# A change to a kernel

A Trainium2 kernel in raw Bass for eight cores. Each change is traced through the code before it is run; then its result is given, and at the end why.

## The inputs

From the reference program:

~~~python
D_MODEL = 1024
BATCH = 8
SEQ = 4096
DEPTH = 2
N_A = DEPTH // 2
N_B = DEPTH - N_A
CONV_WIDTH = 3
N_HEADS = 16
HEAD_DIM = D_MODEL // N_HEADS
D_FF = -(-8 * D_MODEL // (3 * 256)) * 256
Q_BLOCK = 128
N_MOD = 6
LN_EPS = 1e-5
DEEPNORM_ALPHA = (2.0 * DEPTH) ** 0.25
DEEPNORM_BETA = (8.0 * DEPTH) ** -0.25
def setup_inputs(seed: int = 0) -> dict:
    key = jax.random.key(seed)
    ks = jax.random.split(key, 24)
    D, F, H = D_MODEL, D_FF, N_HEADS
    nrm = lambda k, shape, scale: jax.random.normal(k, shape, jnp.float32) * scale
    return {
        "x": nrm(ks[0], (BATCH, SEQ, D), 1.0),
        "c": nrm(ks[1], (BATCH, D), 1.0),
        "w_ada": nrm(ks[2], (DEPTH, D, N_MOD * D), 0.5 * D ** -0.5),
        "b_ada": nrm(ks[3], (DEPTH, N_MOD * D), 0.02),
        "conv_w_in": nrm(ks[4], (N_A, D, 3 * D), D ** -0.5),
        "conv_w": nrm(ks[5], (N_A, CONV_WIDTH, D), CONV_WIDTH ** -0.5),
        "conv_w_out": nrm(ks[6], (N_A, D, D), DEEPNORM_BETA * D ** -0.5),
        "w_ada_kv": nrm(ks[7], (D, 2 * D), 0.5 * D ** -0.5),
        "b_ada_kv": nrm(ks[8], (2 * D,), 0.02),
        "w_k": nrm(ks[9], (D, D), D ** -0.5),
        "w_v": nrm(ks[10], (D, D), DEEPNORM_BETA * D ** -0.5),
        "w_f": nrm(ks[11], (D, H), D ** -0.5),
        "b_f": jax.random.uniform(ks[12], (H,), jnp.float32, 1.0, 5.0),
        "attn_w_q": nrm(ks[13], (N_B, D, D), D ** -0.5),
        "attn_w_o": nrm(ks[14], (N_B, D, D), DEEPNORM_BETA * D ** -0.5),
        "ffn_w_gate": nrm(ks[15], (DEPTH, D, F), D ** -0.5),
        "ffn_w_up": nrm(ks[16], (DEPTH, D, F), D ** -0.5),
        "ffn_w_down": nrm(ks[17], (DEPTH, F, D), DEEPNORM_BETA * F ** -0.5),
        "ln1_g": 1.0 + nrm(ks[18], (DEPTH, D), 0.02),
        "ln1_b": nrm(ks[19], (DEPTH, D), 0.02),
        "ln2_g": 1.0 + nrm(ks[20], (DEPTH, D), 0.02),
        "ln2_b": nrm(ks[21], (DEPTH, D), 0.02),
    }
~~~

## The kernel

This version passes the check below. Parts that the changes do not touch are left out, as marked.

~~~python
import numpy as np
import concourse.bass as bass
import concourse.mybir as mybir
from concourse.bass_utils import run_bass_kernel_spmd
F32 = mybir.dt.float32
BF16 = mybir.dt.bfloat16
AF = mybir.ActivationFunctionType
ALU = mybir.AluOpType
D = 1024
S = 4096
NH = 16
DFF = 2816
NFC = DFF // 128
TT = 512
NT = S // TT
KC = D // 128
# ... lines 17 to 32 left out
def build():
    nc = bass.Bass("TRN2", target_bir_lowering=False)
    pe, act, dve, pool, sp = nc.tensor, nc.scalar, nc.vector, nc.gpsimd, nc.sync
    sem = nc.alloc_semaphore
    A = nc.alloc_sbuf_tensor
    now = [0]
    def din(name, shape, dt=F32):
        return nc.dram_tensor(name, shape, dt, kind="ExternalInput").ap()
    x = din("x", [S, D])
    cT = din("cT", [128, 8])
    w_ada = din("w_ada", [2, D, 6 * D])
    b_all = din("b_all", [128, 112])
    w_ada_kv = din("w_ada_kv", [D, 2 * D])
    conv_w_in = din("conv_w_in", [D, 3 * D])
    convw = din("convw", [128, 24])
    conv_w_out = din("conv_w_out", [D, D])
    w_k = din("w_k", [D, D])
    w_v = din("w_v", [D, D])
    w_f = din("w_f", [D, NH])
    b_f = din("b_f", [NH, 1])
    w_q = din("w_q", [D, D])
    w_o = din("w_o", [D, D])
    w_gate = din("w_gate", [2, D, DFF])
    w_up = din("w_up", [2, D, DFF])
    w_down = din("w_down", [2, DFF, D])
    lnv = din("lnv", [128, 64])
    ident_in = din("ident", [128, 128])
    mask_in = din("trimask", [128, 512])
    out = nc.dram_tensor("out", [S, D], F32, kind="ExternalOutput").ap()
    AXS = [nc.dram_tensor("axs%d" % i, [NT, 128, KC * TT], F32).ap() for i in range(3)]
# ... lines 63 to 69 stand in the diff
    identb = A("identb", [128, 128], BF16)
    onesb = A("onesb", [128, 128], BF16)
    maskb = A("maskb", [128, 128], BF16)
    modT = A("modT", [128, 112], F32)
    bT = A("bT", [128, 112], F32)
    lnvt = A("lnvt", [128, 64], F32)
    cvw = A("cvw", [128, 24], F32)
    cin = A("cin", [128, 8], F32)
    cact = A("cact", [128, 8], F32)
    nbf = A("nbf", [NH, 1], F32)
    epsc = A("epsc", [128, 1], F32)
    onec = A("onec", [128, 1], F32)
    Wf = A("Wf", [128, KC, NH], BF16)
    pv = A("pv", [128, NV * 8], F32)
    carry = A("carry", [128, KC, 2], F32)
    CAR = A("CAR", [NH, 1], F32)
    arena0 = (nc.sbuf_base + 31) // 32 * 32
    def at(name, kb, shape, dt):
        return nc.alloc_sbuf_tensor_at(name, shape, dt, offset=arena0 + int(kb * 1024))
    def mvec(l, v):
        return modT[:, l * 48 + v * 8: l * 48 + v * 8 + 8]
# ... lines 91 to 96 left out
    def flat(t):
        return t[:, :, :].rearrange("p a b -> p (a b)")
# ... lines 99 to 136 left out
        dve.tensor_scalar(out=pvec(i), in0=src, scalar1=s, scalar2=None, op0=ALU.mult).then_inc(pv_s, 1)
        npv[0] += 1
    def pv_one_plus(i, src, s):
        dve.tensor_scalar(out=pvec(i), in0=src, scalar1=1.0, scalar2=s, op0=ALU.add, op1=ALU.mult).then_inc(pv_s, 1)
        npv[0] += 1
    def pv_second_norm(l):
        b = 1 + 5 * l
        pv_one_plus(b + 4, mvec(l, 4), 1.0)
        dve.wait_ge(pv_s, npv[0])
        dve.tensor_tensor(out=pvec(b + 2), in0=lvec(0, l), in1=pvec(b + 4), op=ALU.mult).then_inc(pv_s, 1)
        dve.tensor_tensor(out=pvec(b + 3), in0=lvec(1, l), in1=pvec(b + 4), op=ALU.mult).then_inc(pv_s, 1)
        npv[0] += 2
        dve.wait_ge(pv_s, npv[0])
        dve.tensor_tensor(out=pvec(b + 3), in0=pvec(b + 3), in1=mvec(l, 3), op=ALU.add).then_inc(pv_s, 1)
        npv[0] += 1
    c_a_out = [sem("c_aout%d" % i) for i in range(3)]
    c_h_out = sem("c_hout")
    ada_ev = sem("ada_ev")
    m_in = sem("m_in")
    wf_in = sem("wf_in")
# ... lines 157 to 163 stand in the diff
    def load_first_values(h):
        sp.dma_start(out=VB0[h % 6][:, :, :], in_=VSd[h, :, 0:TT // 128, :]).then_inc(kv0_in[h % 6], 16)
    Wq = at("Wq", 28, [128, KC, D], BF16)
    Wo = at("Wo", 144, [128, KC, D], BF16)
    def stage_conv():
        acc = [at("acc%d" % i, 4 * i, [128, 1024], F32) for i in range(2)]
        stg = [at("mstg%d" % i, 8 + 4 * i, [128, 1024], F32) for i in range(5)]
        Win = at("Win", 28, [128, 2, 3, KC, 512], BF16)
        Wout = at("Wout", 76, [128, KC, D], BF16)
        XT = at("XT", 92, [128, 4, D], F32)
        H = at("H", 108, [128, KC, TT], BF16)
        H2 = at("H2", 116, [128, KC, TT], BF16)
        Z = at("Z", 124, [128, KC, TT], BF16)
        U = [at("U%d" % i, 132 + 2.125 * i, [128, TT + 2], F32) for i in range(2)]
        VSb = [at("VSb%d" % i, 136.25 + 2 * i, [128, TT], F32) for i in range(2)]
        CV = [at("CV%d" % i, 140.25 + 2 * i, [128, TT], F32) for i in range(2)]
        AXs = [at("AX%d" % i, (162, 178, 146)[i], [128, KC, TT], F32) for i in range(3)]
        RB = at("RB", 194, [128, KC, TT], BF16)
        RS = at("RS", 202, [128, TT], F32)
        c_in = sem("c_in")
# ... lines 184 to 189 left out
        xT = sem("xT")
# ... lines 191 to 205 left out
        lno = sem("c_lno")
# ... lines 207 to 237 left out
        def load_x(t):
            if t > 0:
                sp.wait_ge(xT, 8 * t)
            sp.dma_start(out=XT[:, :, :], in_=x[t * TT:(t + 1) * TT, :].rearrange("(s p) d -> p s d", p=128)
                         ).then_inc(x_in, 16)
        def store(t):
            sp.wait_ge(lno, 8 * t + 8)
            sp.dma_start(out=AXS[0][t], in_=flat(AXs[t % 3])).then_inc(c_a_out[t % 3], 16)
            sp.dma_start(out=HS[0][t], in_=flat(H2)).then_inc(c_h_out, 16)
# ... lines 247 to 252 left out
            load_x(1)
            wait_w(sp, ("Win", 2, 0))
            for i in range(16, 28):
                load_ada(i)
            load_x(2)
            for i in range(28, NADA):
                load_ada(i)
            for t in range(2, NT):
                store(t - 2)
                if t + 1 < NT:
                    load_x(t + 1)
        def pool_prog():
            pool.dma_start(out=maskb[:, :], in_=mask_in[:, 0:128]).then_inc(m_in, 16)
            pool.dma_start(out=Wf[:, :, :], in_=w_f.rearrange("(kc p) n -> p kc n", p=128)).then_inc(wf_in, 16)
            pool.wait_ge(ada_acc, 11)
            for i, (n0, n) in enumerate(((0, 256), (256, 256), (512, 512))):
                for part in PARTS:
                    load_w(("Win", i, part), Win[:, n0 // 512, part, :, n0 % 512:n0 % 512 + n],
                           conv_w_in[:, part * D + n0:part * D + n0 + n].rearrange("(kc p) n -> p kc n", p=128))
            load_mat("Wout", Wout, conv_w_out)
# ... lines 273 to 283 stand in the diff
                if n == 9:
                    pool.wait_ge(yc, 8 * NT)
                load_gate_up(0, n)
            pool.wait_ge(c_a_out[1], 16 * 3)
            for n in range(8, 11):
                load_down(0, n)
        def pe_transposes(t, ch):
            if ch == 0:
                pe.wait_ge(x_in, 16 * (t + 1))
            pe_wait_bank(("cx", t, ch))
            for s_ in range(4):
                ins = pe.transpose(rbank(("cx", t, ch))[:, s_ * 128:(s_ + 1) * 128],
                                   XT[:, s_, ch * 128:(ch + 1) * 128], ident[:, :])
            ins.then_inc(xT, 1)
        def pe_ada(v):
            pe.wait_ge(ada_acc, 8 * v + 8)
            if v > 0:
                pe.wait_ge(ada_ev, v)
            if v == 5:
                pe.wait_ge(lnr, 1)
# ... lines 304 to 373 left out
        def act_transposed(t, ch):
# ... lines 375 to 377 left out
            act.wait_ge(xT, 8 * t + ch + 1)
# ... lines 379 to 394 left out
        def act_affine(t, m):
# ... lines 396 to 402 left out
            act.activation(out=ax[:, m, :], in_=ax[:, m, :], func=AF.Identity,
                           scale=aG[:, m:m + 1], bias=aB[:, m:m + 1]).then_inc(lno, 1)
# ... lines 405 to 574 left out
        def sp_next():
            sp.wait_ge(bcv, 24 * NT)
            sp.wait_ge(xT, 8 * NT)
# ... lines 578 to 604 left out
    def load_down(l, n):
        load_w(("dn", l, n), Wd[l][n // 4][:, 2 * n % 8:2 * n % 8 + 2, :],
               w_down[l][n * 256:(n + 1) * 256, :].rearrange("(f p) n -> p f n", p=128))
# ... lines 608 to 612 left out
    def stage_ffn(l, ax_in, h_in, ax_dst, gvec, aG, aB, final, before):
# ... lines 614 to 616 left out
        AX = at(q + "AX", (162, 160)[l], [128, KC, TT], F32)
# ... lines 618 to 629 left out
        a_ld = fsem("a_ld")
# ... lines 631 to 643 left out
        lno = fsem("lno")
        a_out = fsem("aout")
# ... lines 646 to 699 left out
        def pe_front(t):
            h = Hs[t % 2]
            pe.wait_ge(h_ld[t % 2], 16 * ((T0 + t) // 2 + 1))
            for f in range(NFC):
                for k in range(2):
# ... lines 705 to 708 left out
                    if t == 0 and final and f == 2 and k == 0:
                        pe.wait_ge(ot_s, NT * NH)
# ... lines 711 to 735 left out
        def pe_back(t):
# ... lines 737 to 760 left out
            if final:
                for n in range(8):
                    s_, half = n // 2, n % 2
                    if n < 2:
                        pe.wait_ge(lno, 8 * (T0 + t) + 4 + 4 * half)
                    pe_wait_bank(("fo", t, n))
                    for k in range(4):
                        ins = pe.transpose(rbank(("fo", t, n))[:, k * 128:(k + 1) * 128],
                                           AX[:, half * 4 + k, s_ * 128:(s_ + 1) * 128], ident[:, :])
# ... lines 770 to 780 left out
        def act_back(t):
            yield
            yield
            for m in range(KC):
                if t == NT - 1:
                    act.wait_ge(cen, 8 * (T0 + t) + m + 1)
                    act.activation(out=Hs[t % 2][:, m, :], in_=AX[:, m, :], func=AF.Square).then_inc(sq_s, 1)
# ... lines 788 to 798 left out
            for m in range(KC):
                act.wait_ge(nrm, 8 * (T0 + t) + m + 1)
                act.activation(out=AX[:, m, :], in_=AX[:, m, :], func=AF.Identity,
                               scale=aG[:, m:m + 1], bias=aB[:, m:m + 1]).then_inc(lno, 1)
# ... lines 803 to 860 left out
        def dve_down(t):
            a0 = A0[t]
            dve.wait_ge(a_ld, 16 * (T0 + t + 1))
            for m in range(KC):
                dve.wait_ge(yc, 8 * (T0 + t) + m + 1)
                dve.scalar_tensor_tensor(out=AX[:, m, :], in0=rbank(("fd", l, t, m))[:, :], scalar=gvec[:, m:m + 1],
                                         in1=AX[:, m, :], op0=ALU.mult, op1=ALU.add).then_inc(y_used, 1)
                if m > 0:
# ... lines 869 to 871 left out
                    dve.tensor_tensor(out=RS[:, :], in0=AX[:, 0, :] if m == 1 else RS[:, :], in1=AX[:, m, :],
                                      op=ALU.add).then_inc(acc_s, 1)
            dve_two_terms(RS, Hs[t % 2], 0, a0 + 7)
        def dve_back(t):
# ... lines 876 to 879 left out
            for m in range(KC):
                dve.scalar_tensor_tensor(out=AX[:, m, :], in0=banks[6][:, :], scalar=-1.0 / D, in1=AX[:, m, :],
# ... lines 882 to 888 left out
                dve.tensor_tensor(out=RS[:, :] if m == 0 else SQ[:, :], in0=AX[:, m, :], in1=AX[:, m, :],
# ... lines 890 to 899 left out
            for m in range(KC):
                dve.tensor_tensor(out=AX[:, m, :], in0=AX[:, m, :], in1=RS[:, :], op=ALU.mult).then_inc(nrm, 1)
# ... lines 902 to 913 left out
        def load_h(t):
            if t >= 2:
                sp.wait_ge(var_s, T0 + t - 1)
            sp.dma_start(out=flat(Hs[t % 2]), in_=h_in[t]).then_inc(h_ld[t % 2], 16)
        def store(t):
            sp.wait_ge(lno, 8 * (T0 + t) + 8)
            sp.dma_start(out=ax_dst[t], in_=flat(AX)).then_inc(a_out, 16)
# ... lines 921 to 936 left out
        def sp_prog():
# ... lines 938 to 941 left out
            sp.dma_start(out=flat(AX), in_=ax_in[0]).then_inc(a_ld, 16)
# ... lines 943 to 945 left out
            for t in range(1, NT):
                if t + 1 < NT:
                    load_h(t + 1)
                if not final:
                    store(t - 1)
                    sp.wait_ge(a_out, 16 * t)
                else:
                    sp.wait_ge(oT, 8 * t)
                sp.dma_start(out=flat(AX), in_=ax_in[t]).then_inc(a_ld, 16)
# ... lines 955 to 963 left out
            dve_down(t)
        if final:
            for back in (pe_back, act_back, dve_back):
                for _ in back(NT - 1):
                    pass
            return None
        def sp_next():
            sp.wait_ge(up_s, NFC * NT)
            sp.wait_ge(a_out, 16 * 2)
            yield
            sp.wait_ge(yc, KC * NT)
            yield
            store(NT - 1)
            sp.wait_ge(a_out, 16 * NT)
            yield
        return (lambda: pe_back(NT - 1)), (lambda: act_back(NT - 1)), (lambda: dve_back(NT - 1)), sp_next, up_s, yc
    def stage_kv(before):
        Wk = at("Wk", 44, [128, KC, D], BF16)
        Wv = at("Wv", 60, [128, KC, D], BF16)
        AXs = [at("AXk%d" % i, (0, 92)[i], [128, KC, TT], F32) for i in range(2)]
# ... lines 984 to 990 stand in the diff
        ONE16 = at("ONE16", 192, [NH, TT], F32)
        FB4 = at("FB4", 24, [NH, 4, TT], BF16)
        up_done, down_done = before[4], before[5]
        a_ld = [sem("k_ald%d" % i) for i in range(2)]
        hk_act = sem("hk_act")
        hk_dve = sem("hk_dve")
        hq_act = sem("hq_act")
        hq_dve = sem("hq_dve")
        hq_out = [sem("hq_out%d" % i) for i in range(2)]
        f_s = sem("k_f")
        lf_s = sem("k_lf")
        nf_s = sem("k_nf")
        fb_s = sem("k_fb")
        fb_out = sem("k_fbout")
        k_s = sem("k_k")
        kev_act = sem("k_kev_act")
        kev_dve = sem("k_kev_dve")
        k_out = [sem("k_kout%d" % i) for i in range(2)]
# ... lines 1009 to 1015 stand in the diff
        qA, qB = pvec(13), mvec(1, 0)
        KS4 = KSd[:, 0:64, :].rearrange("(pr a) d t -> a d pr t", a=2)
        VS4 = VSd.rearrange("h p j c -> p h j c")
        for c in range(NT):
            take(("kf", c))
            for pr in range(KC):
                take(("kk", c, pr))
            for n in range(8):
                take(("kv", c, n))
        def free_k(c, pr):
            n = 8 * c + pr
            pe.wait_ge((kev_act, kev_dve)[n % 2], n // 2 + 1)
        def free_v(c, n):
            n = 8 * c + n
            pe.wait_ge((vev_act, vev_dve)[n % 2], n // 2 + 1)
        freed["kf"] = lambda c: pe.wait_ge(lf_s, 2 * c + 1)
        freed["kk"] = free_k
        freed["kv"] = free_v
        def pe_tile(c):
            HKV = HKVs[c % 2]
# ... lines 1036 to 1040 left out
            for kc in range(KC):
                ins = pe.matmul(rbank(("kf", c))[0:NH, :], Wf[:, kc, :], HKV[:, kc, :], start=(kc == 0), stop=(kc == KC - 1))
# ... lines 1043 to 1065 left out
        def act_hkv(c):
            AX, HKV = AXs[c % 2], HKVs[c % 2]
            act.wait_ge(a_ld[c % 2], 16 * (c // 2 + 1))
            if c >= 2:
                act.wait_ge(v_s, 8 * (c - 1))
            for ch in range(0, KC, 1 if c == 0 else 2):
                act.activation(out=HKV[:, ch, :], in_=AX[:, ch, :], func=AF.Identity,
# ... lines 1073 to 1078 left out
                               scale=qA[:, ch:ch + 1], bias=qB[:, ch:ch + 1]).then_inc(hq_act, 1)
        def act_tile(c):
            act.wait_ge(f_s, c + 1)
            if c > 0:
                act.wait_ge(nf_s, c)
            act.activation(out=LF[:, :], in_=rbank(("kf", c))[0:NH, :], func=AF.Exp, scale=-1.0,
                           bias=nbf[:, 0:1]).then_inc(lf_s, 1)
            act.wait_ge(lf_s, 2 * c + 1)
            act.activation(out=LF[:, :], in_=LF[:, :], func=AF.Ln, bias=1.0).then_inc(lf_s, 1)
            act_hq(c)
            yield
            if c >= 2:
                act.wait_ge(k_out[c % 2], 32 * (c // 2))
            for pr in range(0, KC, 2):
                act.wait_ge(k_s, 8 * c + pr + 1)
                act.activation(out=KTs[c % 2][:, pr, :], in_=rbank(("kk", c, pr))[:, :],
                               func=AF.Copy).then_inc(kev_act, 1)
                yield
                yield
            if c + 1 < NT:
                act_hkv(c + 1)
# ... lines 1100 to 1110 stand in the diff
                yield
        def dve_hkv(c):
            AX, HKV = AXs[c % 2], HKVs[c % 2]
            dve.wait_ge(a_ld[c % 2], 16 * (c // 2 + 1))
            if c >= 2:
                dve.wait_ge(v_s, 8 * (c - 1))
            for ch in range(1, KC, 2):
                dve.tensor_scalar(out=HKV[:, ch, :], in0=AX[:, ch, :], scalar1=kvA[:, ch:ch + 1],
                                  scalar2=kvB[:, ch:ch + 1], op0=ALU.mult, op1=ALU.add).then_inc(hk_dve, 1)
        def dve_hq(c):
            dve.wait_ge(a_ld[c % 2], 16 * (c // 2 + 1))
            if c == 0:
                dve.wait_ge(f_s, 1)
            if c >= 2:
                dve.wait_ge(hq_out[c % 2], 16 * (c // 2))
            for ch in range(1, KC, 2):
                dve.tensor_scalar(out=HQs[c % 2][:, ch, :], in0=AXs[c % 2][:, ch, :], scalar1=qA[:, ch:ch + 1],
                                  scalar2=qB[:, ch:ch + 1], op0=ALU.mult, op1=ALU.add).then_inc(hq_dve, 1)
        def dve_gate(c):
            dve.wait_ge(lf_s, 2 * c + 2)
# ... lines 1131 to 1147 left out
            dve.tensor_copy(out=FB4[:, 3, :], in_=NR[:, :]).then_inc(fb_s, 1)
        def dve_tile(c):
            if c == 0:
                dve.memset(ONE16[:, :], 1.0).then_inc(init_s, 1)
                dve.memset(CAR[:, :], 0.0).then_inc(init_s, 1)
                dve.memset(FB4[:, 0, :], -1.0).then_inc(init_s, 1)
            dve_hq(c)
            yield
            dve_gate(c)
            if c >= 2:
                dve.wait_ge(k_out[c % 2], 32 * (c // 2))
            for pr in range(1, KC, 2):
                yield
                yield
                dve.wait_ge(k_s, 8 * c + pr + 1)
                dve.tensor_copy(out=KTs[c % 2][:, pr, :], in_=rbank(("kk", c, pr))[:, :]).then_inc(kev_dve, 1)
            if c + 1 < NT:
                dve_hkv(c + 1)
            for n in range(1, 8, 2):
                yield
# ... lines 1168 to 1178 stand in the diff
            load_mat("Wk", Wk, w_k)
# ... lines 1180 to 1187 stand in the diff
                pool.wait_ge(hq_dve, 4 * c + 4)
                pool.dma_start(out=HQd[c], in_=flat(HQs[c % 2])).then_inc(hq_out[c % 2], 16)
                pool.wait_ge(fb_s, 5 * c + 5)
                pool.dma_start(out=KSd[:, 64:68, c * TT:(c + 1) * TT], in_=FB4[:, :, :]).then_inc(fb_out, 16)
            for q in range(4):
                wait_w(pool, ("Wq", q))
                wait_w(pool, ("Wo", q))
            pool.wait_ge(fb_out, 16 * NT)
            for i in range(2):
                pool.wait_ge(hq_out[i], 16 * (NT // 2))
        def sp_prog():
            ends = before[3]()
            for c in range(2):
                next(ends)
                sp.dma_start(out=flat(AXs[c]), in_=AXS[1][c]).then_inc(a_ld[c], 16)
            for c in range(NT):
                if c == 2:
                    next(ends)
                if c == NT - 1:
                    sp.wait_ge(hk_act, 4 * c + 4)
                    sp.wait_ge(hk_dve, 4 * c - 4)
                    sp.wait_ge(hq_act, 4 * c)
# ... lines 1210 to 1217 stand in the diff
                    sp.wait_ge(hk_act, 4 * c + 8)
                    sp.wait_ge(hk_dve, 4 * c)
                    sp.wait_ge(hq_act, 4 * c + 4)
                    sp.wait_ge(hq_dve, 4 * c + 4)
                    sp.dma_start(out=flat(AXs[c % 2]), in_=AXS[1][c + 2]).then_inc(a_ld[c % 2], 16)
                sp.wait_ge(kev_act, 4 * c + 4)
                sp.wait_ge(kev_dve, 4 * c + 4)
                for a in range(2):
                    sp.dma_start(out=KS4[a, :, :, c * TT:(c + 1) * TT],
                                 in_=KTs[c % 2][a * 64:(a + 1) * 64, :, :]).then_inc(k_out[c % 2], 16)
                if c == NT - 1:
                    sp.wait_ge(k_s, 8 * NT)
                    for h in range(6):
                        load_first_values(h)
                for s_ in range(4):
# ... lines 1233 to 1243 stand in the diff
            for c in range(NT):
                yield from tile(c)
        weave(all_tiles(pe_tile), halved(before[0]()), 1, now)
        act_hkv(0)
        weave(all_tiles(act_tile), halved(before[1]()), 1, now)
        weave(all_tiles(dve_tile), halved(before[2]()), 1, now)
        return v_s, v_out, fb_out, k_out, hq_out, hk_act, hk_dve, vev_act, vev_dve
    def stage_attn(v_done, v_stored, f_stored, k_stored, hq_stored, hk_act, hk_dve, vev_act, vev_dve):
        ax_stored = fsem("aout")
        AX = at("AXa", 160, [128, KC, TT], F32)
        HQs = [at("HQ%d" % i, 16 * i, [128, KC, TT], BF16) for i in range(2)]
        QTs = [at("QT%d" % i, (92, 116)[i], [68, NH, TT], BF16) for i in range(2)]
# ... lines 1256 to 1268 stand in the diff
        q_s = sem("a_q")
        q_ev = sem("a_qev")
        s_s = sem("a_s")
        exp_s = sem("a_exp")
        pv_s = sem("a_pv")
        rl_s = sem("a_rl")
        tr_s = sem("a_tr")
        ot_ev = sem("a_otev")
        y_used = sem("a_y")
        rb_r = sem("a_rb")
        mean_s = sem("a_mean")
        mn_s = sem("a_mn")
        q_act = sem("a_qact")
        sq_s = sem("a_sq")
        h4_s = sem("a_h4")
        kv_in = [sem("kvin%d" % i) for i in range(3)]
        kvh_in = [sem("kvhin%d" % i) for i in range(6)]
        HALF = range(NH, 4 * NH)
        cen = sem("a_cen")
        var_s = sem("a_var")
# ... lines 1289 to 1295 stand in the diff
        base = [0]
        for c in range(NT):
            base.append(base[-1] + NH * NG[c])
        STEP = [1, 1, 1] + [2] * (NT - 3)
        def until(p):
            while now[0] < p:
                yield
        def group(c, k):
            if k < 2 * c:
                return [(2 * k, 0, 0), (2 * k + 1, 0, TT)]
            if k == 2 * c:
                return [(4 * c, 0, 0), (4 * c + 1, 128, TT), (4 * c + 3, 384, TT + 384)]
            return [(4 * c + 2, 256, 0)]
        def width(c, k):
            return 2 * TT if k <= 2 * c else 256
        VALUE, TURN = 2, 5
        def heads(g):
            if g < NH:
                return KB0[g % 6], VB0[g % 6], kv0_in[g % 6], 32 * (g // 6 + 1)
            if g in HALF:
                s = (g - NH) % 6
                return (KB[s // 2][:, s % 2 * (S // 2):(s % 2 + 1) * (S // 2)],
                        VB[s // 2][:, s % 2 * (S // 256):(s % 2 + 1) * (S // 256), :], kvh_in[s], 32 * ((g - NH) // 6 + 1))
            s = (g - 4 * NH) % 3
            return KB[s], VB[s], kv_in[s], 32 * ((g - 4 * NH) // 3 + 1)
        def reader_before(g):
            if g < NH:
                return g - 6
            if g in HALF:
                return g - 6 if g - 6 in HALF else -1
            if g < 4 * NH + 3:
                return max(b for b in HALF if (b - NH) % 6 // 2 == g - 4 * NH)
            return g - 3
        def locate(i):
            c = max(k for k in range(NT) if base[k] <= i)
            return c, (i - base[c]) // NG[c], (i - base[c]) % NG[c]
        def ends_head(i):
            c, h, k = locate(i)
            return k == NG[c] - 1
        def ends_pair(i):
            return ends_head(i) and locate(i)[1] % 2 == 1
        C0 = [8 * min(c, 2) + 16 * max(c - 2, 0) for c in range(NT)]
        def at_slot(c, s):
            return base[c] + 1 + s * (NH * NG[c] - 4) // 144
        def at_q(c, k):
            if c == 0:
                return 4 + k * (NH * NG[0] - 6) // 64
            return at_slot(c, k if k < 32 else 72 + k if k < 48 else 80 + k)
        def at_y(c, k):
# ... lines 1345 to 1351 stand in the diff
        for c in range(NT):
            for pr in range(KC):
                i = base[c] + (2 * pr + 2) * NG[c] - 1 + TURN
                uses.append((i, -1, ("tr", c, pr), (i, -1)))
                if c + 1 < NT:
                    uses.append((at_q(c, 8 * pr), 0, ("q", c + 1, pr), (at_q(c, 8 * pr + 7), 0)))
            end = base[NT] + 100 if c + 1 == NT else 0
            for m in range(KC):
                uses.append((end + at_y(c, 8 * m), 1, ("y", c, m), (end + at_y(c, 8 * m + 7), 1)))
            uses.append((end + at_y(c, 64), 2, ("mean", c, 0), (end + at_y(c, 71) + 1, 1)))
            uses.append((end + at_y(c, 72), 3, ("var", c, 0), (end + at_y(c, 79), 1)))
        uses.sort(key=lambda u: u[0:2])
        last = [((-300, 0), None), ((-200, 0), None)]
        side, used_by = {}, {}
        for u in uses:
            b = min((b for b in range(2) if last[b][0] < u[0:2]), key=lambda k: last[k][0])
            side[u[2]], used_by[u[2]] = b, last[b][1]
            last[b] = (u[3], u[2])
        def sbank(key):
            return banks[6 + side[key]]
# ... lines 1372 to 1435 left out
        def pe_score(c, h, k, i):
            g = NH * c + h
# ... lines 1438 to 1454 left out
        def pe_value(c, h, k, i):
            g = NH * c + h
# ... lines 1457 to 1475 left out
        def pe_prog():
# ... lines 1477 to 1480 left out
            for i in range(base[NT] + TURN):
                now[0] = i
                if i < base[NT]:
                    pe_score(*locate(i), i)
                if 0 <= i - VALUE < base[NT]:
                    pe_value(*locate(i - VALUE), i - VALUE)
                if i >= TURN and ends_pair(i - TURN):
                    pe_turn(locate(i - TURN)[0], locate(i - TURN)[1] // 2)
                next(bg)
            flush(bg)
        def beside(back, front):
            going = []
            while now[0] < base[NT] + TURN or going:
                if now[0] in base[0:NT]:
                    c = base.index(now[0])
                    going += [front(c + 1)] if c + 1 < NT else []
                    going += [back(c - 1)] if c > 0 else []
                going = [g for g in going if next(g, 1) is None]
                yield
        def flush(bg):
            now[0] = 10 ** 6
            for _ in bg:
                pass
# ... lines 1504 to 1510 stand in the diff
            act.activation(out=PT[i % 4][:, 0:width(c, k)], in_=pairs[i % 2][:, 0:width(c, k)],
                           func=AF.Exp).then_inc(exp_s, 1)
        def act_front(c):
            for pr in range(KC if c in (1, 2, 3) else 0):
                yield from until(at_q(c - 1, 8 * pr + 7))
                act.wait_ge(q_s, 8 * c + pr + 1)
                if c == 1 and pr == 0:
                    act.wait_ge(q_one, 2)
                act.activation(out=QTs[c % 2][0:64, 2 * pr + 1, :], in_=sbank(("q", c, pr))[64:128, :], func=AF.Copy,
                               scale=0.125).then_inc(q_act, 1)
        def act_back(c):
            for m in range(KC if c < 2 else 0):
                yield from until(at_y(c, 71) + 3 + m * STEP[c + 1])
                act.wait_ge(cen, C0[c] + m + 1)
                act.activation(out=H4[:, m, :], in_=AX[:, m, :], func=AF.Square).then_inc(sq_s, 1)
            yield from until(at_y(c, 79) + 1)
            act.wait_ge(var_s, c + 1)
            if c > 0:
                act.wait_ge(nrm, 8 * c)
            act.activation(out=RS[:, :], in_=sbank(("var", c, 0))[:, :], func=AF.Ln, scale=1.0 / D,
# ... lines 1531 to 1535 left out
            for m in range(KC if c < 2 else 0):
                yield from until(at_y(c, 79) + 7 + m * STEP[c + 1])
                act.wait_ge(h4_s, 8 * c + m + 1)
                act.activation(out=AX[:, m, :], in_=AX[:, m, :], func=AF.Identity, scale=pvec(6)[:, m:m + 1],
                               bias=pvec(7)[:, m:m + 1]).then_inc(lno, 1)
        def act_prog():
            bg = beside(act_back, act_front)
            for i in range(base[NT]):
# ... lines 1544 to 1547 left out
        def dve_head(c, h, i):
            g = NH * c + h
# ... lines 1550 to 1555 left out
            d0 = (h % 2) * 64
            dve.tensor_tensor(out=OK[g // 2 % 2][:, :, d0:d0 + 64], in0=o[:, :, 0:64],
                              in1=RL[g % 2][:, :].unsqueeze(2).to_broadcast([128, 4, 64]), op=ALU.mult).then_inc(ot_s, 1)
        def dve_turned(c, pr):
            if pr == 0 and c >= 2:
                dve.wait_ge(wo_s, 8 * (c - 1))
            dve.wait_ge(tr_s, 8 * c + pr + 1)
            dve.tensor_copy(out=OTs[c % 2][:, pr, :],
                            in_=sbank(("tr", c, pr)).bitcast(BF16)[:, 0:TT]).then_inc(ot_ev, 1)
        def dve_front(c):
            QT = QTs[c % 2]
            for pr in range(KC):
                if c > 0:
                    yield from until(at_q(c - 1, 8 * pr + 7))
                dve.wait_ge(q_s, 8 * c + pr + 1)
                if pr == 0 and c < 2:
                    dve.wait_ge((ax_stored, q_one)[c], (16 * NT, 2)[c])
                for a in range(1 if c in (1, 2, 3) else 2):
                    dve.tensor_scalar(out=QT[0:64, 2 * pr + a, :], in0=sbank(("q", c, pr))[a * 64:(a + 1) * 64, :],
                                      scalar1=0.125, scalar2=None, op0=ALU.mult).then_inc(q_ev, 1)
        def dve_back(c):
# ... lines 1577 to 1585 stand in the diff
                dve.wait_ge(y_used, 8 * c + m + 1)
                dve.tensor_copy(out=H4[:, m, :], in_=AX[:, m, :]).then_inc(rb_r, 1)
            for m in range(KC):
                yield from until(at_y(c, 71) + 2 + (m * STEP[c + 1] if c + 1 < NT else m // 2))
                if m == 0:
                    dve.wait_ge(mean_s, c + 1)
                    dve.tensor_scalar(out=MN[:, :], in0=sbank(("mean", c, 0))[:, :], scalar1=-1.0 / D, scalar2=None,
                                      op0=ALU.mult).then_inc(mn_s, 1)
                    dve.wait_ge(mn_s, c + 1)
                dve.tensor_tensor(out=AX[:, m, :], in0=AX[:, m, :], in1=MN[:, :], op=ALU.add).then_inc(cen, 1)
                if c < 2:
                    continue
                dve.wait_ge(cen, C0[c] + 2 * m + 1)
                dve.tensor_tensor(out=H4[:, m, :], in0=AX[:, m, :], in1=AX[:, m, :], op=ALU.mult).then_inc(cen, 1)
            hA, hB, aG, aB = pvec(8), pvec(9), pvec(6), pvec(7)
            for m in range(KC):
                yield from until(at_y(c, 79) + (6 + m * STEP[c + 1] if c + 1 < NT else 3 + m // 2))
                if m == 0:
                    dve.wait_ge(lnr, 2 * c + 2)
                n = 8 * c + m
                dve.tensor_tensor(out=AX[:, m, :], in0=AX[:, m, :], in1=RS[:, :], op=ALU.mult).then_inc(nrm, 1)
                dve.wait_ge(nrm, n + 1)
                dve.tensor_scalar(out=H4[:, m, :], in0=AX[:, m, :], scalar1=hA[:, m:m + 1], scalar2=hB[:, m:m + 1],
# ... lines 1609 to 1613 left out
                dve.tensor_scalar(out=AX[:, m, :], in0=AX[:, m, :], scalar1=aG[:, m:m + 1], scalar2=aB[:, m:m + 1],
                                  op0=ALU.mult, op1=ALU.add).then_inc(lno, 1)
        def dve_prog():
# ... lines 1617 to 1619 left out
            for i in range(base[NT] + TURN):
                now[0] = i
                if 0 <= i - VALUE < base[NT] and ends_head(i - VALUE):
# ... lines 1623 to 1627 left out
        def sp_prog():
# ... lines 1629 to 1631 left out
            for g in (*range(6, 9), *range(NH, NH + 3), *range(9, NH), *range(NH + 3, NT * NH)):
                c, h, b = g // NH, g % NH, reader_before(g)
                if b >= 0:
                    sp.wait_ge(pv_s, base[b // NH] + (b % NH + 1) * NG[b // NH])
                if c == 0:
                    load_first_keys(h)
                    load_first_values(h)
                    continue
                n = (c + 1) * TT
                kb, vb, there, _ = heads(g)
                sp.dma_start(out=kb[:, 0:n], in_=KSd[h, :, 0:n]).then_inc(there, 16)
                sp.dma_start(out=vb[:, 0:n // 128, :], in_=VSd[h, :, 0:n // 128, :]).then_inc(there, 16)
        def load_hq(c):
            if c > 1:
                pool.wait_ge(q_s, 8 * (c - 1))
            pool.dma_start(out=flat(HQs[c % 2]), in_=HQd[c]).then_inc(hq_ld[c % 2], 16)
        def load_row(c):
            if c < 2:
                pool.wait_ge(q_one, c + 1)
            if c >= 2:
# ... lines 1652 to 1662 stand in the diff
            load_hq(0)
# ... lines 1664 to 1674 stand in the diff
                if c + 2 < NT:
                    load_hq(c + 2)
                if c == NT - 1:
                    pool.wait_ge(q_s, 8 * NT)
                    for n in range(6):
                        load_gate_up(1, n)
                    pool.wait_ge(s_s, base[NT - 1])
                    for n in range(4):
# ... lines 1683 to 1690 stand in the diff
            for n in range(4, 11):
                load_down(1, n)
            store(NT - 1)
        def sp_next():
            sp.wait_ge(wo_s, 8 * (NT - 1))
# ... lines 1696 to 1702 stand in the diff
        sp_prog()
        pe_prog()
        act_prog()
        dve_prog()
        now[0] = 0
        return (lambda: pe_back(NT - 1)), (lambda: act_back(NT - 1)), (lambda: dve_back(NT - 1)), sp_next
    ends = stage_conv()
    ends = stage_ffn(0, AXS[0], HS[0], AXS[1], mvec(0, 5), pvec(11), pvec(12), False, ends)
    ends = stage_attn(*stage_kv(ends))
    stage_ffn(1, AXS[2], HS[1], None, mvec(1, 5), lvec(2, 1), lvec(3, 1), True, ends)
    barrier()
    return nc
_NC = None
def _get_nc():
    global _NC
    if _NC is None:
        _NC = build()
    return _NC
def kernel(x, c, w_ada, b_ada, conv_w_in, conv_w, conv_w_out, w_ada_kv, b_ada_kv,
           w_k, w_v, w_f, b_f, attn_w_q, attn_w_o, ffn_w_gate, ffn_w_up, ffn_w_down,
# ... lines 1723 to 1733 left out
    shared = {
        "w_ada": f(w_ada), "b_all": f(b_all), "w_ada_kv": f(w_ada_kv),
        "conv_w_in": f(conv_w_in)[0], "convw": f(convw), "conv_w_out": f(conv_w_out)[0],
        "w_k": f(w_k), "w_v": f(w_v), "w_f": f(w_f), "b_f": f(b_f).reshape(NH, 1),
# ... lines 1738 to 1749 left out
    return np.stack([np.asarray(r["out"], dtype=np.float32).reshape(S, D) for r in res.results], axis=0)
~~~

## The check

Each version is built for the chip and then run in the instruction-level simulator with its race detector on. The run must end, and the outputs must be finite and agree with the reference within bounds. A version can fail by a data race, a semaphore race, a deadlock, NaN or inf, wrong values, a read of memory that it has not written, or a refusal by the build. The simulator fills memory that was never written with NaN and refuses most reads of bytes that still belong to an earlier tile.

## Change 1, to the kernel above

~~~diff
--- before.py
+++ after.py
@@ -63,7 +63,7 @@
     HS = [nc.dram_tensor("hs%d" % i, [NT, 128, KC * TT], BF16).ap() for i in range(2)]
     HQd = nc.dram_tensor("hqd", [NT, 128, KC * TT], BF16).ap()
     KSd = nc.dram_tensor("ksd", [NH, 68, S], BF16).ap()
-    VSd = nc.dram_tensor("vsd", [NH, 128, S // 128, 128], BF16).ap()
+    VSd = nc.dram_tensor("vsd", [NH, 128, S // 128, 66], BF16).ap()
     pair = [nc.alloc_psum_tensor("pair%d" % i, [128, 1024], F32) for i in range(4)]
     banks = [pair[i // 2][:, (i % 2) * 512:(i % 2) * 512 + 512] for i in range(8)]
     ident = A("ident_sb", [128, 128], F32)
@@ -157,7 +157,7 @@
     ot_s = sem("a_ot")
     wo_s = sem("a_wo")
     KB0 = [at("KBs%d" % i, 8 + i, [68, TT], BF16) for i in range(6)]
-    VB0 = [at("VBs%d" % i, 44 + i, [128, TT // 128, 128], BF16) for i in range(6)]
+    VB0 = [at("VBs%d" % i, 44 + i, [128, TT // 128, 66], BF16) for i in range(6)]
     kv0_in = [sem("kv0in%d" % i) for i in range(6)]
     def load_first_keys(h):
         sp.dma_start(out=KB0[h % 6][:, :], in_=KSd[h, :, 0:TT]).then_inc(kv0_in[h % 6], 16)
@@ -273,11 +273,11 @@
             pool.wait_ge(ada_ev, 6)
             for n in range(3):
                 load_gate_up(0, n)
+            pool.wait_ge(xT, 8 * NT)
+            for n in range(4, 8):
+                load_down(0, n)
             pool.wait_ge(c_a_out[2], 16 * 2)
             for n in range(4):
-                load_down(0, n)
-            pool.wait_ge(xT, 8 * NT)
-            for n in range(4, 8):
                 load_down(0, n)
             pool.wait_ge(bcv, 24 * NT)
             for n in range(3, NGU):
@@ -984,7 +984,7 @@
         HKVs = [at("HKV%d" % i, (16, 76)[i], [128, KC, TT], BF16) for i in range(2)]
         HQs = [at("HQk%d" % i, (184, 108)[i], [128, KC, TT], BF16) for i in range(2)]
         KTs = [at("KT%d" % i, (84, 136)[i], [128, KC, TT], BF16) for i in range(2)]
-        VST = [at("VST%d" % i, 124 + 4 * i, [128, NH, 128], BF16) for i in range(3)]
+        VST = [at("VST%d" % i, 124 + 2.0625 * i, [128, NH, 66], BF16) for i in range(5)]
         LF = at("LF", 198, [NH, TT], F32)
         NF = at("NF", 200, [NH, TT], F32)
         NR = at("NR", 202, [NH, TT], F32)
@@ -1009,7 +1009,7 @@
         v_s = sem("k_v")
         vev_act = sem("k_vev_act")
         vev_dve = sem("k_vev_dve")
-        v_out = [sem("k_vout%d" % i) for i in range(3)]
+        v_out = [sem("k_vout%d" % i) for i in range(5)]
         one_s = sem("k_one")
         init_s = sem("k_init")
         kvA, kvB = pvec(14), kvvec(0)
@@ -1100,11 +1100,11 @@
             for n in range(0, 8, 2):
                 v = 4 * c + n // 2
                 act.wait_ge(v_s, 8 * c + n + 1)
-                if v < 3:
-                    act.wait_ge(one_s, 3)
+                if v < 5:
+                    act.wait_ge(one_s, 5)
                 else:
-                    act.wait_ge(v_out[v % 3], 16 * (v // 3))
-                act.activation(out=VST[v % 3][:, 0:8, 0:64],
+                    act.wait_ge(v_out[v % 5], 16 * (v // 5))
+                act.activation(out=VST[v % 5][:, 0:8, 0:64],
                                in_=rbank(("kv", c, n))[:, :].rearrange("p (h d) -> p h d", d=64),
                                func=AF.Copy).then_inc(vev_act, 1)
                 yield
@@ -1168,11 +1168,11 @@
                 yield
                 v = 4 * c + n // 2
                 dve.wait_ge(v_s, 8 * c + n + 1)
-                if v < 3:
-                    dve.wait_ge(one_s, 3)
+                if v < 5:
+                    dve.wait_ge(one_s, 5)
                 else:
-                    dve.wait_ge(v_out[v % 3], 16 * (v // 3))
-                dve.tensor_copy(out=VST[v % 3][:, 8:16, 0:64],
+                    dve.wait_ge(v_out[v % 5], 16 * (v // 5))
+                dve.tensor_copy(out=VST[v % 5][:, 8:16, 0:64],
                                 in_=rbank(("kv", c, n))[:, :].rearrange("p (h d) -> p h d", d=64)).then_inc(vev_dve, 1)
         def pool_prog():
             pool.wait_ge(up_done, NFC * NT)
@@ -1180,8 +1180,8 @@
             load_mat("Wv", Wv, w_v)
             load_mat("Wq", Wq, w_q)
             pool.wait_ge(down_done, KC * NT)
-            for i in range(3):
-                pool.memset(VST[i][:, :, 64:128], 1.0).then_inc(one_s, 1)
+            for i in range(5):
+                pool.memset(VST[i][:, :, 64:66], 1.0).then_inc(one_s, 1)
             load_mat("Wo", Wo, w_o)
             for c in range(NT):
                 pool.wait_ge(hq_act, 4 * c + 4)
@@ -1210,8 +1210,8 @@
                     sp.wait_ge(hq_dve, 4 * c)
                     sp.wait_ge(k_out[0], 32)
                     sp.wait_ge(fb_out, 16)
-                    for i in range(3):
-                        sp.wait_ge(v_out[i], (32, 16, 16)[i])
+                    for i in range(4):
+                        sp.wait_ge(v_out[i], 16)
                     for h in range(6):
                         load_first_keys(h)
                 if c + 2 < NT:
@@ -1233,11 +1233,11 @@
                     v = 4 * c + s_
                     sp.wait_ge(vev_act, v + 1)
                     sp.wait_ge(vev_dve, v + 1)
-                    sp.dma_start(out=VS4[:, :, v, :], in_=VST[v % 3][:, :, :]).then_inc(v_out[v % 3], 16)
+                    sp.dma_start(out=VS4[:, :, v, :], in_=VST[v % 5][:, :, :]).then_inc(v_out[v % 5], 16)
             for i in range(2):
                 sp.wait_ge(k_out[i], 32 * (NT // 2))
-            for i in range(3):
-                sp.wait_ge(v_out[i], 16 * ((4 * NT - i + 2) // 3))
+            for i in range(5):
+                sp.wait_ge(v_out[i], 16 * ((4 * NT - i + 4) // 5))
         pool_prog()
         sp_prog()
         def all_tiles(tile):
@@ -1256,13 +1256,13 @@
         OTs = [at("OT%d" % i, (184, 176)[i], [128, KC, TT], BF16) for i in range(2)]
         H4 = at("H4", 192, [128, KC, TT], BF16)
         KB = [at("KB%d" % i, 84 - 8 * i, [68, S], BF16) for i in range(3)]
-        VB = [at("VB%d" % i, (52, 60, 108)[i], [128, S // 128, 128], BF16) for i in range(3)]
+        VB = [at("VB%d" % i, (52, 60, 108)[i], [128, S // 128, 66], BF16) for i in range(3)]
         PT = [at("PT%d" % i, 132 + 2 * i, [128, 2 * TT], BF16) for i in range(4)]
         OK = [at("OK%d" % i, 140 + i, [128, 4, 128], BF16) for i in range(2)]
         RL = [at("RL%d" % i, 142 + i, [128, 4], F32) for i in range(2)]
         RS = at("RSa", 200, [128, TT], F32)
         MN = at("MNa", 202, [128, TT], F32)
-        a_ld = sem("a_ald")
+        a_ld = [sem("a_ald%d" % i) for i in range(2)]
         hq_ld = [sem("a_hqld%d" % i) for i in range(2)]
         q_one = sem("a_qone")
         q_row = [sem("a_qrow%d" % i) for i in range(2)]
@@ -1289,7 +1289,8 @@
         lnr = sem("a_lnr")
         nrm = sem("a_nrm")
         lno = sem("a_lno")
-        a_out = sem("a_aout")
+        a_out = [sem("a_aout%d" % i) for i in range(2)]
+        HC = KC // 2
         h_out = sem("a_hout")
         g1 = mvec(1, 2)
         NG = [2 * c + 2 for c in range(NT)]
@@ -1345,7 +1346,7 @@
             if c + 1 == NT:
                 return 1 + k // 8 if k < 64 else 9 if k < 72 else 16
             if c + 2 == NT:
-                return base[c + 1] + 8 + k * (NH * NG[c + 1] - 40) // 80 + (20 if k >= 72 else 0)
+                return base[c + 1] + 8 + k * (NH * NG[c + 1] - 40) // 80 + (8 if k >= 72 else 0)
             return at_slot(c + 1, 32 + k if k < 72 else 48 + k)
         pairs = [pair[0], pair[1]]
         uses = [(pr - 100, 0, ("q", 0, pr), (pr - 100, 0)) for pr in range(KC)]
@@ -1504,7 +1505,8 @@
         def act_exp(c, h, k, i):
             act.wait_ge(s_s, i + 1)
             if i == 0:
-                act.wait_ge(v_stored[2], 16 * ((4 * NT) // 3))
+                for b in (3, 4):
+                    act.wait_ge(v_stored[b], 16 * ((4 * NT - b + 4) // 5))
                 act.wait_ge(k_stored[1], 32 * (NT // 2))
             if i >= 4:
                 act.wait_ge(pv_s, i - 3)
@@ -1577,9 +1579,11 @@
             for m in range(KC):
                 yield from until(at_y(c, 8 * m + 7))
                 if m == 0:
-                    dve.wait_ge(a_ld, 16 * c + 16)
+                    dve.wait_ge(a_ld[0], 16 * c + 16)
                     if c > 0:
                         dve.wait_ge(h_out, 16 * c)
+                if m == HC:
+                    dve.wait_ge(a_ld[1], 16 * c + 16)
                 dve.wait_ge(wo_s, 8 * c + m + 1)
                 dve.scalar_tensor_tensor(out=AX[:, m, :], in0=sbank(("y", c, m))[:, :], scalar=g1[:, m:m + 1],
                                          in1=AX[:, m, :], op0=ALU.mult, op1=ALU.add).then_inc(y_used, 1)
@@ -1652,11 +1656,19 @@
                 pool.wait_ge(s_s, base[c - 1])
             pool.dma_start(out=QTs[c % 2][64:65, :, :],
                            in_=KSd[:, 65, c * TT:(c + 1) * TT].rearrange("(o h) t -> o h t", o=1)).then_inc(q_row[c % 2], 16)
+        def ax_half(i):
+            return AX[:, i * HC:(i + 1) * HC, :].rearrange("p a b -> p (a b)")
         def store(c):
-            pool.wait_ge(lno, 8 * c + 8)
+            for i in range(2):
+                pool.wait_ge(lno, 8 * c + (i + 1) * HC)
+                pool.dma_start(out=AXS[2][c][:, i * HC * TT:(i + 1) * HC * TT], in_=ax_half(i)).then_inc(a_out[i], 16)
             pool.wait_ge(h4_s, 8 * c + 8)
-            pool.dma_start(out=AXS[2][c], in_=flat(AX)).then_inc(a_out, 16)
             pool.dma_start(out=HS[1][c], in_=flat(H4)).then_inc(h_out, 16)
+        def load_ax(c):
+            for i in range(2):
+                if c > 0:
+                    pool.wait_ge(a_out[i], 16 * c)
+                pool.dma_start(out=ax_half(i), in_=AXS[1][c][:, i * HC * TT:(i + 1) * HC * TT]).then_inc(a_ld[i], 16)
         def pool_prog():
             pool.wait_ge(hk_act, 4 * NT + 4)
             pool.wait_ge(hk_dve, 4 * NT - 4)
@@ -1664,11 +1676,11 @@
             pool.wait_ge(ax_stored, 16 * NT)
             pool.memset(QTs[0][64:68, :, :], 1.0).then_inc(q_one, 1)
             load_row(0)
-            for i in range(3):
-                pool.wait_ge(v_stored[i], 16 * ((4 * NT - i + 2) // 3))
+            for i in range(5):
+                pool.wait_ge(v_stored[i], 16 * ((4 * NT - i + 4) // 5))
             load_hq(1)
             pool.memset(QTs[1][64:68, :, :], 1.0).then_inc(q_one, 1)
-            pool.dma_start(out=flat(AX), in_=AXS[1][0]).then_inc(a_ld, 16)
+            load_ax(0)
             for c in range(NT):
                 if c + 1 < NT:
                     load_row(c + 1)
@@ -1683,8 +1695,7 @@
                         load_down(1, n)
                 if c > 0:
                     store(c - 1)
-                    pool.wait_ge(a_out, 16 * c)
-                    pool.dma_start(out=flat(AX), in_=AXS[1][c]).then_inc(a_ld, 16)
+                    load_ax(c)
             pool.wait_ge(pv_s, base[NT])
             for n in range(6, NGU):
                 load_gate_up(1, n)
@@ -1696,7 +1707,8 @@
             sp.wait_ge(h_out, 16)
             yield
             sp.wait_ge(wo_s, 8 * NT)
-            sp.wait_ge(a_out, 16 * NT)
+            for i in range(2):
+                sp.wait_ge(a_out[i], 16 * NT)
             sp.wait_ge(h_out, 16 * NT)
             yield
         pool_prog()
~~~

### Trace

1. The hunks in order.
 - VSd and VB0: last dimension 128 becomes 66.
 - Conv-stage pool program: `load_down(0, 4..7)` with its `xT` wait moves before the `c_a_out[2]` wait and `load_down(0, 0..3)`.
 - VST: three slots of [128, 16, 128] become five of [128, 16, 66], 2.0625 KiB apart from 124.
 - v_out: five semaphores.
 - Act and dve evictions: modulo 5, `one_s` 5.
 - Pool memsets: five, on columns 64:66.
 - sp: the guard before the first-value loads, the store's slot index, the closing waits.
 - stage_attn: VB last dimension 66; `a_ld` and `a_out` become pairs; `HC = 4`.
 - `at_y` for c = 6: offset 20 becomes 8 when k >= 72.
 - `act_exp`: waits on slots 3 and 4.
 - `dve_back`: a second load wait at m == HC.
 - Pool: `ax_half`, a `store` in halves, `load_ax`, five stored waits. `sp_next`: both `a_out`.

2. Sizes. A VST slot is 16*66*2 = 2112 bytes and 2.0625*1024 = 2112, so slots abut, each start a multiple of 32. Starts are 124, 126.0625, 128.125, 130.1875, 132.25; the end is 134.3125, inside the old 124 to 136 and below KT1 at 136. VB0 takes 4*66*2 = 528 bytes of its 1 KiB. VB takes 32*66*2 = 4224 bytes of its former 8 KiB. All footprints shrink.

3. Shapes along the V path. The store pairs `VS4[:, :, v, :]` = [128, 16, 66] with VST [128, 16, 66]. `load_first_values` pairs [128, 4, 66] on both sides. The later load pairs `vb[:, 0:n // 128, :]` with `VSd[h, :, 0:n // 128, :]`; a half slot holds 16 blocks and c = 3 needs 16. Evictions write columns 0:64 and the memset writes 64:66, so all 66 columns have a writer. The moving-operand slice in `pe_value` is left out; the printed consumer uses `o[:, :, 0:64]`, and the reciprocal's input column is left out too. No printed line reads past column 65.

4. VST reuse. v runs 0 to 31. For v = 0..4 act and dve wait `one_s` 5, which the five memsets reach. For v = 5 they wait `v_out[0]` >= 16, the store of v = 0. At v = 17, slot 2 needs 16*3 = 48: v = 2, 7, 12. At v = 31, slot 1 needs 96: v = 1, 6, ..., 26, six stores. The store of v is issued after `vev_act` and `vev_dve` >= v+1, whose producers waited for the slot's earlier store. Hence one store per semaphore is in flight, which respects the Trainium skill's DMA page warning about two DMAs sharing a semaphore. The memset is ordered before the store through `one_s`.

5. Totals. `(4 * NT - i + 4) // 5` gives 36//5 = 7, 35//5 = 7, 34//5 = 6, 33//5 = 6, 32//5 = 6: sum 32, matching slots 0 {0..30}, 1 {1..31}, 2 {2..27}, 3 {3..28}, 4 {4..29}. No wait asks for more than arrives.

6. Does the guard for `load_first_values` still cover what it reads? It reads VSd blocks 0..3, hence v = 0, 1, 2, 3. Those lie in slots 0..3, each the first store, so `sp.wait_ge(v_out[i], 16)` for four slots suffices. The old (32, 16, 16) counted v = 3 as slot 0's second store. The destination at 44 to 50 lies on Wk, and `sp.wait_ge(k_s, 8 * NT)` precedes it unchanged.

7. Reuse of VST bytes in attention. PT begins at 132: PT0 132 to 134, PT1 134 to 136. VST 3 ends at 132.25 and VST 4 covers 132.25 to 134.3125. Act at i = 0 waits on slots 3 and 4 at 16*6 = 96 each, every store of both. Would PT writes at i = 1 need more? They follow on act after those waits. QTs[1], 16 KiB from 116 to 132, covers slots 0 to 3: pool waits all five totals before `pool.memset(QTs[1]...)`, and act and dve wait `q_one` 2 before their c = 1 writes. Closed.

8. The moved weight loads. `load_down(0, 4..7)` writes Wd[0][1], whose address is left out. Before, both `c_a_out[2]` >= 32 and `xT` >= 64 preceded it; now only `xT` does. The pairing suggests an overlay: XT is 16 KiB, equal to one Wd part ([128, 8, 1024] BF16), and AX2 is also 16 KiB and is stored at t = 2 and 5, exactly the count 32. The `xT` wait stood immediately before the second part and the `c_a_out[2]` wait before the first. The address itself cannot be confirmed. XT's last transposes are finished at `xT` 64. On hang: sp issues `load_x(7)` at t = 6, after store(4), and store(5) at t = 7; neither `xT` nor the conv stores need a down weight of FFN 0. Weight waits are keyed by name; how `load_w` counts is left out, and nothing printed ties it to this order.

9. AX halves, loads. `load_ax(0)` issues two DMAs without waits, after the pool's `ax_stored` wait. `ax_half(i)` is [128, 4, 512] flattened to [128, 2048]; the DRAM slice is columns 2048*i to 2048*(i+1). Dve waits `a_ld[0]` >= 16c+16 at m = 0 and `a_ld[1]` at m = 4, before touching AX[:, 4]. Mean, centring and act's square come after these through `y_used`, `rb_r`, `mean_s` and `cen`. For m = 1..3 only half 0 is touched. Closed.

10. AX halves, stores. At c = 0, lno >= 4 releases half 0 and lno >= 8 half 1. Could lno 8c+4 be met by wrong increments? For c < 2 act increments in m order; for c >= 2 dve does. Tile c+1 cannot reach lno until `load_ax(c+1)`, which pool issues after store(c) has waited lno 8c+8. The first four increments are therefore m = 0..3. Does a later instruction touch half 0 while it is stored? The H4 read of AX[:, m] precedes the affine (act waits `h4_s` 8c+m+1), and dve goes on with m = 4..7. Disjoint slices.

11. AX halves, reload. `load_ax(c)` waits `a_out[i]` >= 16c; at c = 7 that is 112, seven stores. The moved `h4_s` wait still stands ahead of the HS store and, in pool order, ahead of the reload, so dve's H4 reads of AX are done. Each a_out and a_ld has one DMA in flight. `sp_next` waits 128 on both halves before the final FFN reads AXS[2], and store(7) supplies the eighth.

12. `at_y` for c = 6, relative to base[7]. k*216//80 + 8 gives mean from 180 to 199, used until 200. Var k = 72 now starts at 194+16 = 210 and k = 79 ends at 213+16 = 229. Transposes come at 36, 68, ..., 196, 228, 260. Does the bank chooser ever find no bank? At 196 mean holds one bank and the other ended at 178. At 210 the banks ended at 200 and 196, and var takes the latter. At 228 var holds one to 229 and the mean bank is free. At 260 both are free. `min` always has a candidate.

13. Could the earlier var matmuls deadlock? Dve's centring and squares are placed at 199+2+2m = 201, 203, ..., 215; PE's var steps begin 210, 213, 215, 218, up to 229. Each producer step precedes its consumer. Act's Ln is at 230 after `var_s`; dve's norm runs at 235 to 249 after `lnr`, and H4 squares have been read by then. Bank reuse at 210 needs the turn copy of step 196, and at 228 `mn_s` of step 201: both earlier.

14. Semaphores grow by four (two v_out, one a_ld, one a_out). The chip has 256; the total cannot be formed from the printed lines.

15. Every count and overlay that can be traced closes. The riskiest new access is PT written over VST slots 3 and 4, closed by `for b in (3, 4): act.wait_ge(v_stored[b], ...)` with 96 each. Residual doubt rests on the unseen Wd[0][1] address and on the unseen slice in `pe_value`. The forecast is that the version passes.

Verdict before the run: it passes the check (chance of passing: 85 in 100).

### Result

The version passed the check. It also gave the right result on a Trainium2 chip.

## Why change 1 passed

A near version deadlocked:

~~~text
DeadlockException: Deadlock detected!
simulate(): machine quiescent with 5 timeline(s) still parked — deadlock:
  Core 0: PE waits for ACT, ACT waits for PE.
  Core 0: PE is stuck at I-15940 (EventSemaphore, just before kernel.py:1451): a_exp (Sem220) is 0 and must be >= 1. ACT I-31600 (Activation, kernel.py:1513) would add 1, but comes 1 instruction after I-31599, where ACT is stuck; 1151 more instructions would add to it.
  Core 0: ACT is stuck at I-31599 (EventSemaphore, just before kernel.py:1513): a_pv (Sem221) is 0 and must be >= 1. PE I-15955 (Matmult, kernel.py:1466) would add 1, but comes 15 instructions after I-15940, where PE is stuck; 1151 more instructions would add to it.
[cut]
~~~

From that version to this one:

~~~diff
--- before.py
+++ after.py
@@ -1506,6 +1506,6 @@
             act.wait_ge(s_s, i + 1)
             if i == 0:
-                for i in (3, 4):
-                    act.wait_ge(v_stored[i], 16 * ((4 * NT - i + 4) // 5))
+                for b in (3, 4):
+                    act.wait_ge(v_stored[b], 16 * ((4 * NT - b + 4) // 5))
                 act.wait_ge(k_stored[1], 32 * (NT // 2))
             if i >= 4:
~~~

The place most easily broken is `act_exp` at `i == 0`. There the new waits on `v_stored` slots 3 and 4 sit in a function whose parameter `i` is read again afterwards. This version loops with `for b in (3, 4)`, so `i` stays 0 and `if i >= 4:` adds no wait on `pv_s`. The first Exp depends only on `s_s` and the finished stores.

The near version looped with `for i in (3, 4)`, which left `i` at 4. The next test was then true, and `act.wait_ge(pv_s, i - 3)` became `a_pv` >= 1. The operands did not change, since `PT[i % 4]` and `pairs[i % 2]` are the same for 4 as for 0.

The message shows this cycle. ACT is stuck just before I-31600 on `a_pv` >= 1. PE's I-15955 would add it but comes 15 instructions after I-15940, where PE waits for `a_exp` >= 1. I-31600 itself would add that one. One plus 1151 more is 1152, and `base[NT]` is 16*(2+4+...+16) = 1152, so the stuck Exp is the first.

Two facts decide it: Python rebinds the parameter in the loop, and the message shows ACT's Exp held behind the added wait and PE's matmul held behind PE's own wait.

The five-slot counts also hold: 7, 7, 6, 6, 6 stores make 32.

The trace in hindsight. The forecast was right. No step that the verdict rests on is false. Two details are off: step 14's 256 semaphores are per NeuronCore, not per chip, and in step 7 `QTs[1]` ends at 132, so it covers slots 0 to 2 and all but the last 0.25 KiB of slot 3; the waits named there still cover it. Step 7 decided it: it found `PT` laid over VST slots 3 and 4 and the act waits of 96 each at `i == 0`. Step 15 quoted `for b in (3, 4)`. Neither asked whether the loop's name disturbs the later uses of `i`, which is the near version's only fault.

Step 3 left open the left-out slice in `pe_value`, step 8 the left-out `Wd` address, and steps 12 and 13 lean on left-out matmul code in `pe_back`. The pass and the right result on the chip settle the slice and the reordered loads for this version as run. Step 14's semaphore total is settled by the build.

To carry over. When a loop is added inside a function that emits instructions, check that its variable does not rebind a parameter read later in a wait threshold or index, since the last loop value can create a wait that closes a cycle between two engines.
